# A change to a kernel

A Trainium2 kernel in Tile. Each change is traced through the code before it is run; then its result is given, and at the end why.

## The inputs

From the reference program:

~~~python
D_MODEL = 1024
BATCH = 1
SEQ = 2048
DEPTH = 1
GRID_W = 64
NA_W = D_MODEL // 2
NA_HEAD_DIM = 64
NA_HEADS = NA_W // NA_HEAD_DIM
NA_KH = 8
NA_KW = 16
ML_W = D_MODEL // 2
ML_HEADS = 4
ML_HEAD_DIM = ML_W // ML_HEADS
MIX_W = NA_W + ML_W
ML_CHUNK = 64
CONV_W = 5
EPS = 1e-6
IN_SPLITS = (NA_W,) * 4 + (ML_W,) * 5 + (ML_HEADS,) * 4
IN_W = 4 * NA_W + 5 * ML_W + 4 * ML_HEADS
HEAD_DIM = 64
MIX_WIDTH = D_MODEL
FOURIER_WIDTH = MIX_WIDTH // 2
ATTN_WIDTH = MIX_WIDTH - FOURIER_WIDTH
N_FOURIER_GROUPS = FOURIER_WIDTH // HEAD_DIM
N_SLOTS = ATTN_WIDTH // HEAD_DIM
DILATED_CONFIGS = ((128, 1), (512, 4), (2048, 16))
N_CFG = len(DILATED_CONFIGS)
N_ATTN_HEADS = N_SLOTS * N_CFG
QKV_WIDTH = N_ATTN_HEADS * HEAD_DIM
IN_WIDTH = 2 * FOURIER_WIDTH + 3 * QKV_WIDTH + ATTN_WIDTH
SPLIT_POINTS = tuple(int(p) for p in np.cumsum([FOURIER_WIDTH, FOURIER_WIDTH, QKV_WIDTH, QKV_WIDTH, QKV_WIDTH]))
NORM_EPS = 1e-6
MASK_VALUE = -1e30
_drawn_inputs = setup_inputs
def setup_inputs(seed=0):
    out = dict(first_inputs(seed))
    for name, value in second_inputs(seed + 1).items():
        if name != "x":
            out[name + "_2"] = value
    return out
def setup_inputs(seed=0):
    import zlib
    import numpy as np
    out = dict(_drawn_inputs(seed))
    spreads = {}
    factors = {'b_ada': 3.652,
     'norm_w': 2.731,
     'conv_b': 8.0,
     'rpb': 8.0,
     'ml_norm_w': 3.635,
     'norm_w_2': 6.355,
     'q_norm_w_2': 8.0,
     'k_norm_w_2': 8.0}
    for name, (base, spread) in spreads.items():
        noise = np.random.default_rng([zlib.crc32(name.encode()), seed]).standard_normal(out[name].shape)
        drawn = base * np.exp(spread * noise) if base else spread * noise
        out[name] = __import__('jax').numpy.asarray(drawn.astype(out[name].dtype))
    for name, factor in factors.items():
        out[name] = (out[name] * factor).astype(out[name].dtype)
    return out
~~~

## The kernel

This version passes the check below. Parts that the changes do not touch are left out, as marked.

~~~python
from contextlib import ExitStack
import numpy as np
import concourse.bass as bass
import concourse.tile as tile
from concourse import bass_isa, mybir
from concourse._compat import with_exitstack
F32 = mybir.dt.float32
F16 = mybir.dt.float16
BF = mybir.dt.bfloat16
I32 = mybir.dt.int32
AF = mybir.ActivationFunctionType
OP = mybir.AluOpType
AX = mybir.AxisListType
PSUM = bass.MemoryType.PSUM
T = 2048
D = 1024
NT = T // 128
KT = D // 128
EPS = 1e-6
# ... lines 20 to 24 left out
def merge(*streams):
    streams = [list(x) for x in streams if x]
    total = [sum(c for c, _ in x) or 1.0 for x in streams]
    done = [0.0] * len(streams)
    pos = [0] * len(streams)
    out = []
    while True:
        best = None
        for i, x in enumerate(streams):
            if pos[i] < len(x):
                f = (done[i] + 0.5 * x[pos[i]][0]) / total[i]
                if best is None or f < best[0]:
                    best = (f, i)
        if best is None:
            return out
        i = best[1]
        out.append(streams[i][pos[i]])
        done[i] += streams[i][pos[i]][0]
        pos[i] += 1
# ... lines 44 to 51 left out
class Arena:
# ... lines 53 to 55 left out
    def take(self, want, top=False):
        n = -(-want // 32) * 32
        fit = [i for i, (o, m) in enumerate(self.free) if m >= n]
        if not fit:
            raise MemoryError(f"{n} words, free {self.free}")
        i = fit[-1 if top else 0]
        o, m = self.free[i]
        if m == n:
            self.free.pop(i)
        else:
            self.free[i] = (o, m - n) if top else (o + n, m - n)
        return Buf(self, o + m - n if top else o, n, want)
# ... lines 68 to 81 left out
    def done(self):
        self.a.give(self.o, self.n)
class Ring:
    def __init__(self, arena, n, words):
        self.all = arena.take(n * words)
        o = self.all.o
        self.b = [Buf(arena, o + i * words, words) for i in range(n)]
        self.i = -1
    def next(self):
        self.i += 1
        return self.b[self.i % len(self.b)]
    def done(self):
        self.all.done()
@with_exitstack
def tile_kernel(ctx: ExitStack, tc: tile.TileContext, A, out):
    nc = tc.nc
    pe, act, dve, pool, sp = nc.tensor, nc.scalar, nc.vector, nc.gpsimd, nc.sync
    big = ctx.enter_context(tc.tile_pool(name="big", bufs=1))
    sm = ctx.enter_context(tc.tile_pool(name="sm", bufs=4))
    dram = ctx.enter_context(tc.tile_pool(name="dram", bufs=1, space=bass.MemoryType.DRAM))
# ... lines 102 to 108 stand in the diff
        if name in DBG:
            return DBG[name]
        return dram.tile(shape, dt, name=name)
    vh_d = dbuf("vh_d", [T, 1024], F16)
    o_na = dbuf("o_na", [T, 512])
    y_d = dbuf("y_d", [T, D])
# ... lines 115 to 117 left out
    ub_d = dbuf("ub_d", [8, T])
    gate_d = dbuf("gate_d", [1, D])
    x2_d = dbuf("x2_d", [T, D])
# ... lines 121 to 128 stand in the diff
        return ps.tile([128, 512], F32, tag="pt", name="pt", bufs=2)
    def st():
        return wk.tile([128, 512], F32, tag="st", name="st", bufs=3)
    def sq_dump():
        return st().bitcast(BF)
    def mm(o, l, r, first, last, **k):
        LAST[0] = pe.matmul(o, lhsT=l, rhs=r, start=first, stop=last, **k)
    def mark(s):
        MARKS.append((s, LAST[0].ins.name))
    def stt(o, a, s, b, op0, op1, e=None):
        (e or dve).scalar_tensor_tensor(o, a, s, b, op0=op0, op1=op1)
    def tt(o, a, b, op, e=None):
        (e or dve).tensor_tensor(out=o, in0=a, in1=b, op=op)
    def ts(o, a, s1, s2, op0, op1=None, e=None):
        if op1 is None:
            (e or dve).tensor_scalar(o, a, s1, None, op0=op0)
        else:
            (e or dve).tensor_scalar(o, a, s1, s2, op0=op0, op1=op1)
    def bcast(ap, n=128):
        return bass.AP(tensor=ap.tensor, offset=ap.offset, ap=[[0, n]] + [list(p) for p in ap.ap])
    def small(tag, n, bufs=2, dt=F32):
        return sm.tile([128, n], dt, tag=tag, name=tag, bufs=bufs)
    def tiles(ap):
        return ap.rearrange("(t p) c -> p t c", p=128)
    def const(name, shape, src):
        t = big.tile(shape, src.dtype, name=name)
        sp.dma_start(out=t, in_=src)
# ... lines 156 to 177 stand in the diff
        ts(m, am, lo, 1e30, OP.max, OP.min)
        ts(p.bitcast(I32), m.bitcast(I32), 0x7F800000, None, OP.bitwise_and)
        ts(s_out.bitcast(I32), p.bitcast(I32), -1, (254 + up) << 23, OP.mult, OP.add)
        ts(u_out, p, 2.0 ** -up, None, OP.mult)
    class WUnit:
        def __init__(self, src, cols, uh, mult=None, rows=None):
            self.src, self.cols, self.uh, self.mult, self.rows = src, cols, uh, mult, rows
            self.n = sum(n for _, n in cols)
        def load(self):
            self.raw = ar.take(KT * self.n, True)
            self.rv = self.raw.t[:, :KT * self.n].rearrange("p (k n) -> p k n", n=self.n)
            v = self.src.rearrange("(k p) c -> p k c", p=128)
            o = 0
            for c0, n in self.cols:
                sp.dma_start(out=self.rv[:, :, o:o + n], in_=v[:, :, c0:c0 + n])
                o += n
        def prep(self):
            step = min(KT, max(1, 1024 // self.n))
            ch = [(k, min(KT, k + step)) for k in range(0, KT, step)]
            L = []
            def begin():
                self.am = small("am", 8)
            L.append(begin)
            for i, (a, b) in enumerate(ch):
# ... lines 202 to 208 stand in the diff
                    else:
                        dve.tensor_reduce(out=self.am[:, a:b], in_=v, axis=AX.X, op=OP.max,
                                          apply_absolute_value=True)
                L.append(f)
            def scale():
                m, r = small("wm", 1), small("wr", 1)
                n = len(ch)
                if self.rows is not None:
                    n = KT
                    tt(self.am, self.am, self.rows[1], OP.mult)
                dve.tensor_reduce(out=m, in_=self.am[:, :n], axis=AX.X, op=OP.max)
                pool.partition_all_reduce(r, m, 128, bass_isa.ReduceOp.max)
                self.s, self.u, self.c = small("ws", 1, 4), small("wu", 1, 4), small("wc", 1, 8)
                if self.rows is None:
                    self.mx = small("wx", 1, 4)
                    dve.tensor_copy(out=self.mx, in_=r)
                pow2(r, self.s, self.u, 14)
                if self.uh is None:
                    dve.tensor_copy(out=self.c, in_=self.u)
                elif isinstance(self.uh, float):
# ... lines 229 to 253 left out
        def stream(self):
            return [(0.01, self.load), (8.0, lambda: None)] + self.prep()
        def now(self):
            self.load()
            run(self.prep())
        def done(self):
            self.pair.done()
    def run(L):
        for _, f in L:
            f()
    def mm_list(kind, a, w, c0, c1):
# ... lines 265 to 270 left out
        for k in range(KT):
            wh, wl = w.hi[:, k, c0:c1], w.lo[:, k, c0:c1]
            hh, hl = HP[:, 0, k, sl], HP[:, 1, k, sl]
# ... lines 274 to 278 left out
    def group(kind, a, w, evac, c0=0, c1=None, parts=3):
        box = {}
        L = []
        per = 24 // parts
        n = 512 if kind == "ch" else (c1 or w.n) - c0
        for q in range(parts):
            def f(q=q):
                if q == 0:
                    box["p"] = pj()
                o = box["p"][:, :n]
                ops = mm_list(kind, a, w, c0, c1 or w.n)
                for i in range(per * q, per * q + per):
                    mm(o, ops[i][0], ops[i][1], i == 0, i == 23)
                if q == parts - 1:
                    evac(a, box["p"][:, :n])
            L.append((per * (n / 2.4 + 2.5), f))
        return L
    def tok_groups(w, evac, c0=0, c1=None, ts_=range(NT)):
# ... lines 297 to 301 left out
        sp.dma_start_transpose(out=dst, in_=src)
    def put_h(t, hh):
        turn(HP.rearrange("p s k n -> p (s k) n")[:, :, 128 * t:128 * t + 128], hh.rearrange("p s c -> p (s c)"))
# ... lines 305 to 310 left out
        sp.dma_start(out=xt[t], in_=A["x"][t * 128:(t + 1) * 128, :])
# ... lines 312 to 315 left out
    sp.dma_start(out=badb.t[:, :2048], in_=bcast(A["b_ada"][0:2048]))
    sp.dma_start(out=nwb.t[:, :1024], in_=bcast(A["norm_w"]))
    uh1 = big.tile([128, 1], F32, name="uh1")
    W = {}
# ... lines 320 to 339 left out
        act.activation(sq_dump(), xt[t], AF.Square, accum_out=ssq[:, t:t + 1])
        rsqrt(rx[:, t:t + 1], ssq[:, t:t + 1], 1.0 / D, EPS)
    def rows_build(t):
# ... lines 343 to 345 left out
        hh = hhr.next().h.rearrange("p (s c) -> p s c", s=2)
# ... lines 347 to 351 left out
    csil = big.tile([128, 8], F32, name="csil")
    ce = small("ce", 8, 1)
    act.activation(ce, ccol, AF.Exp, scale=-1.0)
# ... lines 355 to 362 left out
        sp.dma_start(out=ad[:, :2048], in_=A["w_ada"][k * 128:(k + 1) * 128, 0:2048])
# ... lines 364 to 381 left out
    act.activation(arow, arow, AF.Copy, scale=s1_)
    act.activation(brow_, brow_, AF.Copy, scale=s1_)
# ... lines 384 to 386 left out
    hhr = Ring(ar, 2, 1024)
# ... lines 388 to 391 left out
        sp.dma_start(out=r, in_=bcast(b_in[col:col + 256]))
        return r
    def v_evac(w, row, dst, c0):
        def f(t, p):
            s = st()[:, :w.n]
            stt(s, p, w.c, row, OP.mult, OP.add)
            sp.dma_start(out=dst[t * 128:(t + 1) * 128, c0:c0 + w.n], in_=s)
        return f
    LN = 14 * float(np.log(2.0))
    class Na:
# ... lines 402 to 425 left out
        def project(self, g):
            L = []
            for i in range(2):
                def evac(g, p, i=i):
                    s = st()
                    act.activation(s, p, AF.Identity, scale=self.c[:, i:i + 1], bias=self.b[:, i:i + 1])
                    d = (self.q, self.k)[i].h.rearrange("p (s t) -> p s t", s=2)
                    sl = slice(512 * g, 512 * g + 512)
                    dve.tensor_copy(out=d[:, 0, sl], in_=s)
                    tt(d[:, 1, sl], s, d[:, 0, sl], OP.subtract)
                L += group("ch", g, W["qk", self.p], evac, 128 * i, 128 * i + 128)
            return L
        def load(self):
# ... lines 439 to 460 left out
        def steps(self):
            S = {}
# ... lines 463 to 469 left out
            def a(i):
                R0, n, inner, c = geo(i)
                sp_ = [p2(), p2()]
                for x, y in ((0, 0), (0, 1), (1, 0)):
                    for n0, n1 in ((0, 512), (512, n)):
                        if n1 <= n0:
                            continue
                        for h in range(2):
                            hs = slice(64 * h, 64 * h + 64)
                            mm(sp_[h][:, n0:n1], q[hs, x, 128 * i:128 * i + 128],
                               kk[hs, y, 64 * R0 + n0:64 * R0 + n1], x + y == 0, x == 1)
                for h in range(2):
                    sc, nm, sm_ = scr.next().t, small("nm", 2, 6), small("sme", 1, 8)
                    b = self.bt[h].t
                    bb = b[:, 1024:1600] if inner else b[:, 64 * c:64 * c + 512]
                    dve.tensor_tensor_reduce(out=sc[:, :n], in0=sp_[h][:, :n], in1=bb, op0=OP.add, op1=OP.min,
                                             accum_out=nm[:, 0:1], scale=self.nu, scalar=3e38)
# ... lines 487 to 493 stand in the diff
                    S[i, h] = (PT, sm_)
            def c(h):
                def f(i):
                    R0, n, inner, cc = geo(i)
                    PT, sm_ = S.pop((i, h))
                    o = pt()
                    nt = -(-n // 128)
                    for t in range(nt):
                        kp = min(128, n - 128 * t)
                        for x, y in ((0, 0), (0, 1), (1, 0)):
                            mm(o[:, 0:64], PT[0:kp, 5 * x + t, :], self.V4[0:kp, R0 // 2 + t, h, y],
                               t + x + y == 0, t == nt - 1 and x == 1)
                    rs = small("rs", 1, 4)
                    dve.reciprocal(rs, sm_)
                    if h == 0:
                        S["o", i] = wk.tile([128, 134], F32, tag="o2", name="os", bufs=4)
                    os_ = S["o", i]
                    ts(os_[:, 64 * h:64 * h + 64], o[:, 0:64], rs, nvu, OP.mult, OP.mult)
                    if h == 1:
                        sp.dma_start(out=o_na[128 * i:128 * i + 128, 128 * self.p:128 * self.p + 128],
                                     in_=os_[:, 0:128])
                return f
            return pipeline(list(range(NT)), [(0, 1450, a), (1, 440, c(0)), (1, 440, c(1))])
        def done(self):
            for s in [self.q, self.k, self.v] + self.bt:
                s.done()
# ... lines 520 to 522 left out
    sp.dma_start(out=rv, in_=bcast(b_in[1024:1536]))
# ... lines 524 to 534 left out
        sp.dma_start(out=vh_d[t * 128:(t + 1) * 128, :].rearrange("p (h s d) -> p h s d", h=8, s=2), in_=o)
# ... lines 536 to 541 left out
    for t in range(NT):
        def nxt(t=t):
# ... lines 544 to 560 left out
    scr, phr, ptr = Ring(ar, 4, 576), Ring(ar, 3, 640), Ring(ar, 4, 640)
# ... lines 562 to 564 left out
    def gate_groups():
# ... lines 566 to 569 left out
        def evac(t, p):
            stt(G[:, 16 * t:16 * t + 16], p, W["g"].c, grow, OP.mult, OP.add)
        L = [(1.0, pre)]
        for t in range(NT):
            L += group("tok", t, W["g"], evac, parts=1)
        return L
    def mv_groups(i):
        box = {}
        def evac(t, p):
            if "r" not in box:
                box["r"] = v_evac(W["mv", i], brow(3072 + 256 * i), v_ml, 256 * i)
            box["r"](t, p)
        return tok_groups(W["mv", i], evac) + [(1.0, W["mv", i].done)]
    for p in range(4):
        if p < 3:
            fill = [(1.0, na[p + 1].pre)]
            for g in range(4):
                fill += na[p + 1].project(g)
            fill += [(1.0, W["qk", p + 1].done)]
            if p < 2:
                nx = W["qk", p + 2].stream()
            else:
                nx = W["mv", 0].stream()
# ... lines 593 to 599 stand in the diff
            W["qk", 0].done()
        na[p].done()
    mark("ml0")
    for b_ in (scr, phr, ptr):
        b_.done()
    scr, ptr = Ring(ar, 4, 516), Ring(ar, 2, 512)
    gsl = ar.take(1200)
    ubr, cnb = Ring(ar, 2, 512), ar.take(516)
    G = gsl.t[:, 0:288]
    COL = gsl.t[:, 288:800].rearrange("p (q n h d) -> p q n h d", q=4, n=NT, h=4)
# ... lines 610 to 612 left out
    class Ml:
        def __init__(self, h):
            self.h = h
        def project(self):
            w, h = W["mq", self.h], self.h
            L = []
            def pre():
                self.qk = [ar.take(2064), ar.take(2064)]
                for s in self.qk:
# ... lines 622 to 630 left out
            for i in range(2):
                def evac(g, p, i=i):
                    act.activation(self.qk[i].t[:, 2 + 512 * g:514 + 512 * g], p, AF.Identity, scale=w.c,
                                   bias=bmqk[:, 4 * i + h:4 * i + h + 1])
# ... lines 635 to 651 left out
        def tr(self):
# ... lines 653 to 659 left out
            def f(g):
                p = pt()
                for j in range(4):
                    c0 = 128 * (4 * g + j)
                    pe.transpose(p[:, 128 * j:128 * j + 128], self.qk[1].t[:, c0:c0 + 128], ident)
                act.activation(self.kt.t[:, 512 * g:512 * g + 512], p, AF.Copy, scale=128.0 ** -0.5)
# ... lines 666 to 668 left out
        def steps(self):
# ... lines 670 to 672 left out
            S = {}
# ... lines 674 to 679 left out
            def a(n):
# ... lines 681 to 687 left out
                for d in range(2):
                    c0 = 128 * ch[d]
# ... lines 690 to 707 left out
            def b(n):
# ... lines 709 to 711 left out
                X = buf[:, 256:514].rearrange("p (d e) -> p d e", d=2)
                cur = box.get("cn")
                new = cnb.t[:, 258 * (n % 2):258 * (n % 2) + 258].rearrange("p (d e) -> p d e", d=2)
                for d in range(2):
                    c0 = 128 * ch[d]
# ... lines 717 to 873 left out
    def gate_tanh(key, col0, dst, full):
        def one(i):
            box = {}
            w = W[key, i]
            def evac(t, p):
                if "r" not in box:
                    box["r"] = brow(col0 + 256 * i)
                z = st()
                stt(z[:, 0:256], p, w.c, box["r"], OP.mult, OP.add)
                act.activation(z[:, 256:512], z[:, 0:256], AF.Tanh, scale=0.5)
                o = z[:, 256:512]
                if full:
                    stt(z[:, 0:256], o, 1.0, z[:, 0:256], OP.add, OP.mult)
                    o = z[:, 0:256]
                sp.dma_start(out=dst[128 * t:128 * t + 128, 256 * i:256 * i + 256], in_=o)
            return tok_groups(w, evac) + [(1.0, w.done)]
        return one
    def na_gate(i):
        box = {}
        w = W["nz", i]
        def evac(t, p):
            if t == 0:
                box["r"] = brow(1536 + 256 * i)
            sl = slice(128 * t, 128 * t + 128)
            z, o = st(), rows2.next().t
            sp.dma_start(out=o, in_=o_na[sl, 256 * i:256 * i + 256])
            stt(z[:, 0:256], p, w.c, box["r"], OP.mult, OP.add)
            act.activation(z[:, 256:512], z[:, 0:256], AF.Tanh, scale=0.5)
            stt(z[:, 0:256], z[:, 256:512], 1.0, z[:, 0:256], OP.add, OP.mult)
            stt(o, z[:, 0:256], 0.5, o, OP.mult, OP.mult)
            sp.dma_start(out=y_d[sl, 256 * i:256 * i + 256], in_=o)
        return tok_groups(w, evac) + [(1.0, w.done)]
# ... lines 906 to 908 left out
    run(gate_groups() + [(1.0, W["g"].done)])
    run(merge(ml[0].project(), gate_rows(), W["o", 0].stream()))
    mark("ml")
    run(merge(og(0), ml[0].tr(), W["o", 1].stream()))
    plan = [
        merge(og(1), W["mq", 1].stream()) + merge(ml[1].project(), W["z", 0].stream()),
# ... lines 915 to 921 stand in the diff
        others = [plan[h]]
        if h:
            run(ml[h].tr())
            others.append(ml[h - 1].post())
        run(merge(ml[h].steps(), *others))
# ... lines 927 to 953 stand in the diff
    stt(nw2a, nw2, -1.0, nw2, OP.mult, OP.max)
    def unit2(cols):
        return WUnit(w2, cols, UH2, rows=(nw2, nw2a))
    class Mix:
# ... lines 958 to 963 stand in the diff
            pow2(am, s, u, 14)
            yy = self.yy.next().h.rearrange("p (s c) -> p s c", s=2)
            act.activation(yy[:, 0], y, AF.Copy, scale=s)
# ... lines 967 to 984 stand in the diff
    fnb = ar.take(1024)
    fnr = fnb.t
    sp.dma_start(out=fnr, in_=bcast(A["final_norm_w"]))
    mark("p10")
    xr, yr = Ring(ar, 5, 1024), Ring(ar, 2, 1024)
    yyr, ytr, hhr = Ring(ar, 1, 1024), Ring(ar, 2, 1024), Ring(ar, 1, 1024)
    mix = Mix(wo, yyr, ytr)
    X = {}
    def res(ap, e):
        return ap[128 * e:128 * e + 128]
    def o_loady(t):
        y = yr.next().t[:, :1024]
        sp.dma_start(out=y, in_=res(y_d, t))
        X[t] = y
    def o_split(t):
        mix.split(t, X.pop(t))
# ... lines 1001 to 1023 stand in the diff
        sp.dma_start(out=res(u_d, t), in_=s)
    def u_group(t):
# ... lines 1026 to 1040 stand in the diff
        o = 512 * c + 128 * p
        uw.append(unit2([(1024 + o, 128), (2560 + o, 128), (4096 + o, 128)]))
    uw[0].load()
    KS, VS = 2.0 ** 11, 2.0 ** -20
    C1, C2, C3 = (float(np.cos(2 * np.pi * j / 16)) for j in (1, 2, 3))
    ftb = ar.take(2944)
    sp.dma_start(out=ftb.t, in_=A["ftab"])
# ... lines 1048 to 1051 left out
    ABs = ar.take(1024)
# ... lines 1053 to 1055 left out
    ab = ar.take(512)
    cs_t = ab.t[:, 0:256]
    sp.dma_start(out=cs_t, in_=A["dft64"])
    wf = ab.t[:, 256:512].rearrange("p (t d) -> p t d", d=64)
    sp.dma_start(out=wf, in_=A["w_fourier_2"].rearrange("(t p) d -> p t d", p=128))
    for ct in range(4):
        p = pt()
        mm(p[:, 0:64], cs_t[:, 0:128], wf[:, ct], True, True)
        mm(p[:, 64:128], cs_t[:, 128:256], wf[:, ct], True, True)
        for g in range(2):
            gs_ = slice(64 * g, 64 * g + 64)
            dve.tensor_copy(out=AA[gs_, ct, 64 * g:64 * g + 64], in_=p[gs_, 0:64])
            ts(BB[gs_, ct, 64 * g:64 * g + 64], p[gs_, 64:128], -1.0, None, OP.mult)
    ab.done()
# ... lines 1070 to 1077 stand in the diff
        def steps(self):
            ct = self.ct
            Ls = []
            B = {}
            def blk(x, j0, j1=None):
                return x[:, 128 * j0:128 * (j0 + 1 if j1 is None else j1)]
            def load():
                self.U = ar.take(2048)
                B["U"] = self.U.t
                sp.dma_start(out=self.U.t.rearrange("p (t c) -> p t c", t=NT),
                             in_=tiles(u_d)[:, :, 128 * ct:128 * ct + 128])
            Ls.append((1, load))
            def s1():
                self.G = ar.take(2048)
                B["G"] = self.G.t
                U, G_ = B["U"], B["G"]
                tt(blk(G_, 0, 8), blk(U, 0, 8), blk(U, 8, 16), OP.add)
                tt(blk(U, 8, 16), blk(U, 0, 8), blk(U, 8, 16), OP.subtract)
            Ls.append((1000, s1))
            def s2():
                U, G_ = B["U"], B["G"]
                tt(blk(U, 0, 4), blk(G_, 0, 4), blk(G_, 4, 8), OP.add)
                tt(blk(U, 4, 8), blk(G_, 0, 4), blk(G_, 4, 8), OP.subtract)
                tt(blk(G_, 12, 14), blk(U, 0, 2), blk(U, 2, 4), OP.add)
                tt(blk(G_, 4), blk(U, 0), blk(U, 2), OP.subtract)
                tt(blk(G_, 0), blk(G_, 12), blk(G_, 13), OP.add)
                tt(blk(G_, 8), blk(G_, 12), blk(G_, 13), OP.subtract)
                tt(blk(G_, 12), blk(U, 1), blk(U, 3), OP.subtract)
                tt(blk(U, 0), blk(U, 5), blk(U, 7), OP.subtract)
                tt(blk(U, 1), blk(U, 5), blk(U, 7), OP.add)
                stt(blk(G_, 2), blk(U, 0), C2, blk(U, 4), OP.mult, OP.add)
                stt(blk(G_, 6), blk(U, 0), -C2, blk(U, 4), OP.mult, OP.add)
                stt(blk(G_, 10), blk(U, 1), C2, blk(U, 6), OP.mult, OP.add)
                stt(blk(G_, 14), blk(U, 1), C2, blk(U, 6), OP.mult, OP.subtract)
            Ls.append((2000, s2))
            def s3():
# ... lines 1114 to 1120 stand in the diff
                stt(e, p2_, C2, b0, OP.mult, OP.add)
                stt(f, p2_, -C2, b0, OP.mult, OP.add)
                ts(g, p3_, C3, None, OP.mult)
                stt(g, p1_, C1, g, OP.mult, OP.add)
                ts(h, p3_, -C1, None, OP.mult)
                stt(h, p1_, C3, h, OP.mult, OP.add)
                tt(blk(G_, 1), e, g, OP.add)
                tt(blk(G_, 7), e, g, OP.subtract)
                tt(blk(G_, 3), f, h, OP.add)
                tt(blk(G_, 5), f, h, OP.subtract)
            Ls.append((2000, s3))
            def s3b():
                U, G_ = B["U"], B["G"]
                q1, q2, q3 = (blk(U, j) for j in range(3, 6))
                b4 = blk(U, 12)
                e, f, g, h = (blk(U, j) for j in (9, 10, 11, 13))
                stt(e, q2, C2, b4, OP.mult, OP.add)
                stt(f, q2, C2, b4, OP.mult, OP.subtract)
# ... lines 1139 to 1148 left out
            def s4(k1):
                G_ = B["G"]
# ... lines 1151 to 1178 left out
            def s5(g):
                p = pt()
                for i in range(4):
                    c0 = 512 * g + 128 * i
# ... lines 1183 to 1195 left out
    class Dil:
# ... lines 1197 to 1202 left out
        def project(self):
            w = uw[self.i]
            Ls = []
            S = {}
            r, nb, L = self.r, self.nb, self.L
            nk = 128 if nb == 1 else 512
            def pre():
# ... lines 1210 to 1228 left out
                ts(s_, s_, KS, None, OP.mult)
                ts(self.b[:, :nk], self.b[:, :nk], s_, None, OP.mult)
                self.un = small("qbu", 2, 3)
                for h in range(2):
                    ts(self.un[:, h:h + 1], u_, -sg[h] / KS, None, OP.mult)
                self.vu = small("vu", 1, 3)
                ts(self.vu, w.c, 1.0 / VS, None, OP.mult)
                S["qr"] = qr
            Ls.append((1.0, pre))
            def evac(n, t, p):
                j = n % 4
                if j == 0:
                    S["qk"] = qk4r.next().t[:, :1024].rearrange("p (j c) -> p j c", j=4)
                    S["ss"] = small("ss16", 16)
                act.activation(S["qk"][:, j], p[:, 0:256], AF.Copy, scale=w.c)
                sq = st()[:, 0:256]
                act.activation(sq, p[:, 0:256], AF.Square, scale=w.c)
                v = p[:, 256:384].rearrange("p (h d) -> p h d", h=2)
                hi, lo = self.V4[:, n, :, 0], self.V4[:, n, :, 1]
                act.activation(hi, v, AF.Copy, scale=VS)
                stt(lo, v, VS, hi, OP.mult, OP.subtract)
# ... lines 1250 to 1272 stand in the diff
                e, n0 = divmod(512 * c, L)
                q0 = e * self.Lq + self.Lq - L + n0
                for h in range(2):
                    if r == 16:
                        d = self.Q[:, h, 512 * c:512 * c + 512]
                    else:
                        d = self.Q[:, h, q0:q0 + 512]
                    turn(d.rearrange("p (j n) -> p j n", j=4), o[:, 512 * h:512 * h + 512])
                turn(self.K[:, 4 * c:4 * c + 4].rearrange("p t x n -> p (t x) n"), o[:, 1024:2560])
                if nb > 1 and n0 + 512 == L:
                    q0 = e * self.Lq
# ... lines 1284 to 1290 stand in the diff
            r, L, nb = self.r, self.L, self.nb
            nw = 1 if nb == 1 else 2
            W_ = 128 * nw
            items = [(e, i) for e in range(r) for i in range(nb)]
            S = {}
            bs = self.b[:, :(128 if nb == 1 else 512)]
            def key_tiles(e, i):
                if nb == 1:
                    return [e]
                return [e * nb, e * nb + nb - 1] if i == 0 else [e * nb + i - 1, e * nb + i]
            def span(it, x, hs=slice(0, 128)):
                a = key_tiles(*it)
                if len(a) == 1:
                    return self.K[hs, a[0], x, :]
                return self.K[hs, a[0]:a[1] + 1:a[1] - a[0], x, :]
            def query(it, h, hs=slice(0, 128)):
# ... lines 1307 to 1317 stand in the diff
                    hs = slice(64 * h, 64 * h + 64)
                    mm(sv, query(it, h, hs), span(it, 2, hs), False, True)
# ... lines 1320 to 1326 stand in the diff
                for h in range(2):
                    co = W_ * h
                    act.activation(P[:, co:co + W_], P[:, co:co + W_], AF.Exp, scale=-1.0,
# ... lines 1330 to 1336 stand in the diff
            def c(it):
                e, i = it
                PT, o = S.pop(it)
                p = pt()
                kt = key_tiles(*it)
                for h in range(2):
                    ov = p[:, 64 * h:64 * h + 64]
                    for j, t in enumerate(kt):
                        for x, y in ((0, 0), (0, 1), (1, 0)):
                            mm(ov, PT[:, x, h, j], self.V4[:, t, h, y], j + x + y == 0, j == nw - 1 and x == 1)
                act.activation(o[:, 0:128], p[:, 0:128], AF.Copy, scale=self.vu)
                dst = a_d[self.c].rearrange("(l e) u c -> e l u c", e=r)[e, :, self.p, :]
                if nb == 1:
                    sp.dma_start(out=dst, in_=o[:, 0:132])
                elif i == 0:
                    sp.dma_start(out=dst[L - 64:L], in_=o[0:64, 0:132])
                    sp.dma_start(out=dst[0:64], in_=o[64:128, 0:132])
                else:
                    sp.dma_start(out=dst[128 * i - 64:128 * i + 64], in_=o[:, 0:132])
            return pipeline(items, [(0, 218 * nw, a), (2, 176 * nw, c)])
        def done(self):
            self.S.done()
# ... lines 1359 to 1388 left out
    def gf(i):
        cs = slice(256 * i, 256 * i + 256)
        def load(t):
            G2[t] = ffr.next().t
            sp.dma_start(out=G2[t], in_=f_d[128 * t:128 * t + 128, cs])
        def evac(t, p):
            s = G2.pop(t)
            z = silu2(wgf[i], p)
            stt(s, z, 0.5, s, OP.mult, OP.mult)
            sp.dma_start(out=y_d[128 * t:128 * t + 128, cs], in_=s)
# ... lines 1399 to 1416 left out
    mix = Mix(wo2, yyr, ytr)
    A3 = {}
    def f_load(t):
        sl = slice(128 * t, 128 * t + 128)
        x, y = xr.next().t, yr.next().t
        a3 = a3r.next().t.rearrange("p (c u n) -> p c u n", c=3, u=4)
        for c in range(3):
            sp.dma_start(out=a3[:, c], in_=a_d[c][sl])
        sp.dma_start(out=y[:, 0:512], in_=y_d[sl, 0:512])
        sp.dma_start(out=x, in_=x2_d[sl, :])
        X[t] = (x, y)
        A3[t] = a3
    def f_merge(t):
        a3 = A3[t]
        nm, ss = a3[:, :, :, 130:132], a3[:, :, :, 128:130]
        M = sm.tile([128, 4, 2], F32, tag="M", name="M", bufs=2)
        w = sm.tile([128, 3, 4, 2], F32, tag="mw", name="mw", bufs=2)
        d = sm.tile([128, 3, 4, 2], F32, tag="md", name="md", bufs=2)
        tt(M, nm[:, 0], nm[:, 1], OP.min)
        tt(M, M, nm[:, 2], OP.min)
        tt(w, M[:, None].to_broadcast([128, 3, 4, 2]), nm, OP.subtract)
        act.activation(w, w, AF.Exp)
        tt(d, w, ss, OP.mult)
        tt(M, d[:, 0], d[:, 1], OP.add)
        tt(M, M, d[:, 2], OP.add)
        dve.reciprocal(M, M)
        ts(M, M, 0.5, None, OP.mult)
# ... lines 1444 to 1450 stand in the diff
    def ga_group(t):
        for i in range(2):
            def evac(t, p, i=i):
                z = silu2(wga[i], p)
                o0 = A3[t][:, 0, 2 * i:2 * i + 2, 0:128]
                tt(X[t][1][:, 512 + 256 * i:768 + 256 * i].rearrange("p (u c) -> p u c", u=2),
                   z.rearrange("p (u c) -> p u c", u=2), o0, OP.mult)
            run(group("tok", t, wga[i], evac))
    def f_split(t):
        mix.split(t, X[t][1])
    def f_out(t):
        x, y = X.pop(t)
        sp.dma_start(out=out[128 * t:128 * t + 128, :], in_=x)
    f_load(0)
    run(pipeline(list(range(NT)), [
        (0, 1, lambda t: f_load(t + 1) if t + 1 < NT else None), (0, 1, f_merge), (0, 1, ga_group),
        (0, 1, f_split),
        (1, 1, lambda t: mix.mul(t, 0, X[t][0])), (1, 1, lambda t: mix.mul(t, 1, X[t][0])), (1, 1, f_out)]))
def _tables():
# ... lines 1470 to 1506 left out
    ss = np.block([[np.sin(th), z], [z, np.sin(th)]]) * nrm
# ... lines 1508 to 1542 left out
~~~

## The check

Each version is built for the chip and then run in the instruction-level simulator with its race detector on. The run must end, and the outputs must be finite and agree with the reference within bounds. A version can fail by a data race, a semaphore race, a deadlock, NaN or inf, wrong values, a read of memory that it has not written, or a refusal by the build. The simulator fills memory that was never written with NaN and refuses most reads of bytes that still belong to an earlier tile. Tile gives a tile its slot at its first write; tiles of one tag take their slots in the order in which the code first writes them, while other ready work may be reordered; a deadlock over slots is found when the kernel is built. The race detector takes semaphore waits and drains, with what follows from them, as order. Queue order serves between TensorE's matmuls and transposes, except in the row-tile case below; on another engine it does not order a compute instruction's write after an earlier compute instruction's read, whatever the distance. It also counts as data races, when nothing orders them, two engines on one PSUM bank and 32-partition quadrant, reads included; two matmuls from different row tiles of one tiling mode into one bank and quadrant; and two Pool instructions in which different Q7 cores both read or both write the same 16 partitions, the cores being counted from each operand's start partition. A wait on an engine's compute instruction covers its earlier compute instructions. Most reads of SBUF or PSUM bytes last written under another tensor's name are refused, padding included.

## Change 1, to the kernel above

~~~diff
--- before.py
+++ after.py
@@ -102,7 +102,7 @@
     wk = ctx.enter_context(tc.tile_pool(name="wk", bufs=2))
     psx = ctx.enter_context(ExitStack())
     ps = psx.enter_context(tc.tile_pool(name="ps1", bufs=1, space=PSUM))
-    AW = 32128
+    AW = 32064
     ar = Arena(big.tile([128, AW], F32, name="arena"), AW)
     HP = big.tile([128, 2, KT, T], F16, name="hp")
     def dbuf(name, shape, dt=F32):
@@ -121,8 +121,9 @@
     u_d = dbuf("u_d", [T, 512])
     f_d = dbuf("f_d", [T, 512])
     a_d = [dbuf(f"a_d{c}", [T, 4, 132]) for c in range(3)]
+    npj = 2
     def pj():
-        return ps.tile([128, 512], F32, tag="pj", name="pj", bufs=2)
+        return ps.tile([128, 512], F32, tag="pj", name="pj", bufs=npj)
     def p2():
         return ps.tile([128, 1024], F32, tag="s", name="s", bufs=2)
     def pt():
@@ -156,22 +157,28 @@
         return t
     def col8(name, src):
         return const(name, [128, src.shape[0] // 128], src.rearrange("(j p) -> p j", p=128))
-    def rsqrt(dst, var, scale, eps, e=None):
-        e = e or dve
+    RC = 1.0 / (0.0703125 * 0.375)
+    def rsqrt(dst, var, scale, eps):
         n = dst.shape[-1]
         v, a, b = (small(f"r{x}{n}", n) for x in "vab")
         i = small(f"ri{n}", n, 2, I32)
-        ts(v, var, scale, eps, OP.mult, OP.add)
+        if isinstance(eps, float):
+            ts(v, var, scale * RC * RC, eps * RC * RC, OP.mult, OP.add)
+        else:
+            stt(v, var, scale * RC * RC, eps, OP.mult, OP.add)
         ts(i, v.bitcast(I32), 1, None, OP.logical_shift_right)
-        ts(i, i, -1, 0x5F3759DF, OP.mult, OP.add)
-        cur = i.bitcast(F32)
-        for it in range(3):
-            nxt = dst if it == 2 else b
-            tt(a, cur, cur, OP.mult, e)
-            tt(a, a, v, OP.mult, e)
-            ts(a, a, -0.5, 1.5, OP.mult, OP.add, e)
-            tt(nxt, a, cur, OP.mult, e)
-            cur = nxt
+        ts(i, i, -1, 0x5F3759DF - (1 << 31), OP.mult, OP.add)
+        y = i.bitcast(F32)
+        for z, c, d in ((a, -10.0 / 3, 5.0), (dst, None, -64.0 / 3)):
+            if n == 1:
+                stt(b, y, v, y, OP.mult, OP.mult)
+            else:
+                tt(b, y, y, OP.mult)
+                tt(b, b, v, OP.mult)
+            if c is not None:
+                stt(b, b, c, b, OP.add, OP.mult)
+            stt(z, b, d, y, OP.add, OP.mult)
+            y = z
     def pow2(am, s_out, u_out, up, lo=1e-30):
         n = am.shape[-1]
         m, p = small(f"pw{n}", n, 4), small(f"pp{n}", n, 4)
@@ -202,7 +209,7 @@
                 def f(i=i, a=a, b=b):
                     v = self.rv[:, a:b]
                     if self.mult is not None:
-                        tt(v, v, self.mult()[:, None, :].to_broadcast([128, b - a, self.n]), OP.mult)
+                        tt(v, v, self.mult()[:, None, :].to_broadcast([128, b - a, self.n]), OP.mult, pool)
                     if self.rows is None:
                         dve.tensor_reduce(out=self.am[:, i:i + 1], in_=v, axis=AX.XY, op=OP.max,
                                           apply_absolute_value=True)
@@ -487,7 +494,7 @@
                     ts(nm[:, 1:2], nm[:, 0:1], LN, None, OP.add)
                     act.activation(sc[:, :n], sc[:, :n], AF.Exp, scale=-1.0, bias=nm[:, 1:2], accum_out=sm_)
                     Q = phr.next().h.rearrange("p (s n) -> p s n", s=2)
-                    dve.tensor_copy(out=Q[:, 0, :n], in_=sc[:, :n])
+                    act.activation(Q[:, 0, :n], sc[:, :n], AF.Copy)
                     tt(Q[:, 1, :n], sc[:, :n], Q[:, 0, :n], OP.subtract)
                     PT = ptr.next().h.rearrange("p (x n) -> p x n", n=128)
                     turn(PT, Q.rearrange("p s n -> p (s n)"))
@@ -593,7 +600,26 @@
             run(merge(na[p].steps(), merge(fill, nx) + na[p + 1].load()))
         else:
             rows_ = Ring(ar, 2, 256)
-            fill = merge(mv_groups(0), W["mv", 1].stream())
+            gate_b = ar.take(1024)
+            gate = gate_b.t
+            sp.dma_start(out=gate, in_=bcast(A["b_ada"][2048:3072]))
+            def gate_half(i):
+                gs = [ar.take(512) for _ in range(KT)]
+                def load():
+                    for k, g_ in enumerate(gs):
+                        c0 = 2048 + 512 * i
+                        sp.dma_start(out=g_.t, in_=A["w_ada"][128 * k:128 * k + 128, c0:c0 + 512])
+                def mul():
+                    p_ = pj()
+                    for k, g_ in enumerate(gs):
+                        mm(p_, csil[:, k:k + 1].to_broadcast([128, 128]), g_.t, k == 0, k == KT - 1)
+                        g_.done()
+                    tt(gate[:, 512 * i:512 * i + 512], gate[:, 512 * i:512 * i + 512], p_, OP.add)
+                return [(1.0, load), (7000.0, mul)]
+            gl = [gate_half(i) for i in range(2)]
+            wo = [WUnit(A["w_out"], [(256 * i, 256)], None, lambda i=i: gate[:, 256 * i:256 * i + 256])
+                  for i in range(4)]
+            fill = merge(mv_groups(0), W["mv", 1].stream(), gl[0] + gl[1])
             fill += merge(mv_groups(1), W["g"].stream() + W["mq", 0].stream())
             run(merge(na[p].steps(), fill))
         if p == 0:
@@ -915,7 +941,7 @@
         merge(zg(0), W["z", 1].stream()) + merge(zg(1), W["mq", 2].stream())
         + merge(ml[2].project(), W["mq", 3].stream()),
         merge(ml[3].project(), W["nz", 0].stream()),
-        merge(na_gate(0), W["nz", 1].stream()) + na_gate(1),
+        merge(na_gate(0), W["nz", 1].stream()) + merge(na_gate(1), wo[0].stream() + wo[1].stream()),
     ]
     rows2 = Ring(ar, 2, 256)
     for h in range(4):
@@ -927,27 +953,8 @@
     for b in (gsl, ubr, cnb, scr, ptr, rows_, rows2):
         b.done()
     mark("p10prep")
-    gs = [ar.take(2048) for _ in range(4)]
-    for i, s in enumerate(gs):
-        sp.dma_start(out=s.t.rearrange("p (k c) -> p k c", k=2),
-                     in_=A["w_ada"][256 * i:256 * i + 256, 2048:3072].rearrange("(k p) c -> p k c", p=128))
-    gp = p2()
-    for half in range(2):
-        for k in range(KT):
-            c0 = (k % 2) * 1024 + 512 * half
-            mm(gp[:, 512 * half:512 * half + 512], csil[:, k:k + 1].to_broadcast([128, 128]),
-               gs[k // 2].t[:, c0:c0 + 512], k == 0, k == KT - 1)
-    gate_b = ar.take(1024)
-    gate = gate_b.t
-    sp.dma_start(out=gate, in_=bcast(A["b_ada"][2048:3072]))
-    tt(gate, gate, gp, OP.add)
-    for s in gs:
-        s.done()
-    wo = [WUnit(A["w_out"], [(512 * i, 512)], None, lambda i=i: gate[:, 512 * i:512 * i + 512]) for i in range(2)]
-    wo[0].load()
     run(ml[3].post())
-    run(wo[0].prep())
-    wo[1].now()
+    run(wo[2].stream() + wo[3].stream())
     gate_b.done()
     UH2 = 2.0 ** -9
     nw2a = big.tile([128, 8], F32, name="nw2a")
@@ -958,6 +965,9 @@
         def __init__(self, ws, yy, yt):
             self.ws, self.yy, self.yt = ws, yy, yt
             self.S = {}
+            self.wc = small("mixc", len(ws), 1)
+            for i, w in enumerate(ws):
+                dve.tensor_copy(out=self.wc[:, i:i + 1], in_=w.c)
         def split(self, t, y):
             am, s, u = small("yam", 1), small("ys", 1, 3), small("yu", 1, 4)
             dve.tensor_reduce(out=am, in_=y, axis=AX.X, op=OP.max, apply_absolute_value=True)
@@ -967,18 +977,22 @@
             stt(yy[:, 1], y, s, yy[:, 0], OP.mult, OP.subtract)
             yt = self.yt.next().h.rearrange("p (s k n) -> p s k n", s=2, k=KT)
             turn(yt.rearrange("p s k n -> p (s k) n"), yy.rearrange("p s c -> p (s c)"))
-            self.S[t] = (yt, u)
-        def mul(self, t, i, x):
-            yt, u = self.S[t]
-            w = self.ws[i]
+            c = small("yc", len(self.ws), 4)
+            ts(c, self.wc, u, None, OP.mult)
+            self.S[t] = (yt, c)
+        def mul(self, t, j, x):
+            yt, c = self.S[t]
+            n = self.ws[0].n
             p = pj()
-            for k in range(KT):
-                mm(p, yt[:, 0, k, :], w.hi[:, k, :], k == 0, False)
-                mm(p, yt[:, 0, k, :], w.lo[:, k, :], False, False)
-                mm(p, yt[:, 1, k, :], w.hi[:, k, :], False, k == KT - 1)
-            c = small("yc", 1, 4)
-            tt(c, u, w.c, OP.mult)
-            stt(x[:, 512 * i:512 * i + 512], p, c, x[:, 512 * i:512 * i + 512], OP.mult, OP.add)
+            for i in range(512 * j // n, 512 * (j + 1) // n):
+                w = self.ws[i]
+                o = p[:, n * i - 512 * j:n * (i + 1) - 512 * j]
+                for k in range(KT):
+                    mm(o, yt[:, 0, k, :], w.hi[:, k, :], k == 0, False)
+                    mm(o, yt[:, 0, k, :], w.lo[:, k, :], False, False)
+                    mm(o, yt[:, 1, k, :], w.hi[:, k, :], False, k == KT - 1)
+                xs = x[:, n * i:n * (i + 1)]
+                stt(xs, o, c[:, i:i + 1], xs, OP.mult, OP.add)
     w2 = A["w_in_2"]
     wu = unit2([(0, 512)])
     wu.now()
@@ -1001,23 +1015,27 @@
     def o_loadx(t):
         X[t] = xr.next().t[:, :1024]
         sp.dma_start(out=X[t], in_=res(A["x"], t))
+    eps2 = big.tile([128, 2], F32, name="eps2")
+    dve.memset(eps2[:, 0:1], EPS * RC * RC)
+    dve.memset(eps2[:, 1:2], EPS * RC * RC * UH2 * UH2)
     def o_norm(t):
-        x = X[t]
-        s1, r1 = small("s1", 1), small("r1", 1)
-        act.activation(sq_dump(), x, AF.Square, accum_out=s1)
-        rsqrt(r1, s1, 1.0 / D, EPS, dve)
-        stt(x, x, r1, fnr, OP.mult, OP.mult)
-        sp.dma_start(out=res(x2_d, t), in_=x)
-    def o_h(t):
-        x = X.pop(t)
-        s2, r2 = small("s2", 1), small("r2", 1)
-        act.activation(sq_dump(), x, AF.Square, accum_out=s2)
-        rsqrt(r2, s2, 1.0 / D, EPS, dve)
-        ts(r2, r2, 1.0 / UH2, None, OP.mult)
-        hh = hhr.next().h.rearrange("p (s c) -> p s c", s=2)
-        act.activation(hh[:, 0], x, AF.Copy, scale=r2)
-        stt(hh[:, 1], x, r2, hh[:, 0], OP.mult, OP.subtract)
-        put_h(t, hh)
+        s, r = small("s12", 2), small("r12", 2)
+        if t in (0, NT):
+            dve.memset(s, 1.0)
+        if t < NT:
+            act.activation(sq_dump(), X[t], AF.Square, accum_out=s[:, 0:1])
+        if t:
+            act.activation(sq_dump(), X[t - 1], AF.Square, scale=UH2, accum_out=s[:, 1:2])
+        rsqrt(r, s, 1.0 / D, eps2)
+        if t < NT:
+            stt(X[t], X[t], r[:, 0:1], fnr, OP.mult, OP.mult)
+            sp.dma_start(out=res(x2_d, t), in_=X[t])
+        if t:
+            x = X.pop(t - 1)
+            hh = hhr.next().h.rearrange("p (s c) -> p s c", s=2)
+            act.activation(hh[:, 0], x, AF.Copy, scale=r[:, 1:2])
+            stt(hh[:, 1], x, r[:, 1:2], hh[:, 0], OP.mult, OP.subtract)
+            put_h(t - 1, hh)
     def u_evac(t, p):
         s = st()
         act.activation(s, p, AF.Copy, scale=wu.c)
@@ -1026,15 +1044,15 @@
         run(group("tok", t, wu, u_evac))
     run(pipeline(list(range(NT)), [
         (0, 1, o_loady), (2, 1, o_loadx), (1, 1, o_split), (5, 1, u_group),
-        (2, 1, lambda t: mix.mul(t, 0, X[t])), (2, 1, lambda t: mix.mul(t, 1, X[t])),
-        (3, 1, o_h), (2, 1, o_norm)]))
+        (2, 1, lambda t: mix.mul(t, 0, X[t])), (2, 1, lambda t: mix.mul(t, 1, X[t])), (2, 1, o_norm),
+        (3, 1, lambda t: o_norm(NT) if t == NT - 1 else None)]))
     for w in wo + [wu]:
         w.done()
     for r in (xr, yr, yyr, ytr, hhr, fnb):
         r.done()
     mark("four")
-    qk4r, ops, ub0 = Ring(ar, 1, 1024), Ring(ar, 1, 1280), ar.take(7936)
-    scr, phr, ptr = Ring(ar, 3, 512), Ring(ar, 2, 512), Ring(ar, 3, 512)
+    qk4r, ops, ub0 = Ring(ar, 2, 1024), Ring(ar, 1, 1280), ar.take(7936)
+    scr, phr, ptr = Ring(ar, 2, 512), Ring(ar, 2, 512), Ring(ar, 3, 512)
     uw = []
     for i in range(12):
         c, p = divmod(i, 4)
@@ -1070,8 +1088,9 @@
     run(uw[0].prep())
     psx.close()
     ps = psx.enter_context(tc.tile_pool(name="ps2", bufs=1, space=PSUM))
+    npj = 3
     def p1():
-        return ps.tile([128, 512], F32, tag="s1", name="s1", bufs=4)
+        return ps.tile([128, 512], F32, tag="s1", name="s1", bufs=3)
     class Four:
         def __init__(self, ct):
             self.ct = ct
@@ -1114,7 +1133,7 @@
                 U, G_ = B["U"], B["G"]
                 for n in range(1, 4):
                     tt(blk(U, n - 1), blk(U, 8 + n), blk(U, 16 - n), OP.subtract)
-                    tt(blk(U, n + 2), blk(U, 8 + n), blk(U, 16 - n), OP.add)
+                    tt(blk(U, n + 2), blk(U, 8 + n), blk(U, 16 - n), OP.add, pool)
                 p1_, p2_, p3_ = (blk(U, j) for j in range(3))
                 b0, b4 = blk(U, 8), blk(U, 12)
                 e, f, g, h = (blk(U, j) for j in (9, 10, 11, 13))
@@ -1250,23 +1269,28 @@
                 dve.tensor_reduce(out=S["ss"][:, 4 * j:4 * j + 4], in_=sq.rearrange("p (h d) -> p h d", d=64),
                                   axis=AX.X, op=OP.add)
                 if j == 3:
-                    rr = small("rr16", 16)
-                    rsqrt(rr, S["ss"], 1.0 / 64, EPS)
-                    kc = rr.rearrange("p (j x) -> p j x", x=4)[:, :, 2:4]
-                    ts(kc, kc, KS, None, OP.mult)
-                    split(n // 4, S["qk"], rr)
-            def split(c, qk, rr):
+                    S["qk", n // 4] = S["qk"], S["ss"]
+            def norm(c):
+                qk, ss = S["qk", c]
+                rr = small("rr16", 16)
+                rsqrt(rr, ss, 1.0 / 64, EPS)
+                kc = rr.rearrange("p (j x) -> p j x", x=4)[:, :, 2:4]
+                ts(kc, kc, KS, None, OP.mult)
                 h16 = qk.rearrange("p j (h d) -> p (j h) d", d=64)
                 tt(h16, h16, rr[:, :, None].to_broadcast([128, 16, 64]), OP.mult)
-                q, k = qk[:, :, 0:128], qk[:, :, 128:256]
+                q = qk[:, :, 0:128]
                 tt(q, q, S["qr"][:, None, :].to_broadcast([128, 4, 128]), OP.mult)
-                o = ops.next().h
+            def split_q(c):
+                q = S["qk", c][0][:, :, 0:128].rearrange("p j (h d) -> p j h d", d=64)
+                S["o", c] = o = ops.next().h
                 oq = o[:, 0:1024].rearrange("p (h j x d) -> p j h x d", h=2, j=4, x=2)
-                ok = o[:, 1024:2560].rearrange("p (j x d) -> p j x d", j=4, d=64)
-                q, k = (x.rearrange("p j (h d) -> p j h d", d=64) for x in (q, k))
                 for h in range(2):
                     act.activation(oq[:, :, h, h], q[:, :, h], AF.Copy)
                     tt(oq[:, :, h, 1 - h], q[:, :, h], oq[:, :, h, h], OP.subtract)
+            def split_k(c):
+                k = S["qk", c][0][:, :, 128:256].rearrange("p j (h d) -> p j h d", d=64)
+                o = S["o", c]
+                ok = o[:, 1024:2560].rearrange("p (j x d) -> p j x d", j=4, d=64)
                 act.activation(ok[:, :, 0:4:2], k, AF.Copy)
                 act.activation(ok[:, :, 1:4:2], k, AF.Copy)
                 tt(ok[:, :, 4:6], k, ok[:, :, 0:4:2], OP.subtract)
@@ -1284,7 +1308,13 @@
                     pool.tensor_copy(out=self.Q[:, :, q0:q0 + 64], in_=self.Q[:, :, q0 + L:q0 + L + 64])
             for e in range(r):
                 for n in range(nb):
-                    Ls += group("tok", (e + 128 * r * n, r), w, lambda t, p, n=e * nb + n: evac(n, t, p))
+                    t = e * nb + n
+                    Ls += group("tok", (e + 128 * r * n, r), w, lambda _, p, n=t: evac(n, _, p))
+                    for d, f in ((4, norm), (5, split_q), (6, split_k)):
+                        if t >= d and (t - d) % 4 == 0:
+                            Ls.append((1.0, lambda f=f, c=(t - d) // 4: f(c)))
+            for f in (norm, split_q, split_k):
+                Ls.append((1.0, lambda f=f: f(3)))
             Ls.append((1.0, w.done))
             return Ls
         def steps(self):
@@ -1307,11 +1337,12 @@
                 q0 = it[0] * self.Lq + 128 * it[1]
                 return self.Q[hs, h, q0:q0 + 128]
             def a(it):
-                s = [p1(), p1()]
+                sb = p1()
+                s = [sb[:, 0:W_], sb[:, W_:2 * W_]]
                 o = wk.tile([128, 134], F32, tag="o2", name="o2", bufs=4)
                 P = scr.next().t
                 for h in range(2):
-                    sv = s[h][:, 0:W_]
+                    sv = s[h]
                     if nw == 2:
                         sv = sv.rearrange("p (t n) -> p t n", t=2)
                     mm(sv, query(it, h), span(it, h), True, False)
@@ -1320,7 +1351,7 @@
                 var = 256 if nb > 1 and it[1] == 0 else 0
                 for h in range(2):
                     co = W_ * h
-                    dve.tensor_tensor_reduce(out=P[:, co:co + W_], in0=s[h][:, 0:W_], in1=bs[:, var:var + W_],
+                    dve.tensor_tensor_reduce(out=P[:, co:co + W_], in0=s[h], in1=bs[:, var:var + W_],
                                              op0=OP.add, op1=OP.min, accum_out=o[:, 130 + h:131 + h],
                                              scale=self.un[:, h:h + 1], scalar=3e38)
                 ts(o[:, 132:134], o[:, 130:132], LN, None, OP.add)
@@ -1330,7 +1361,7 @@
                                    bias=o[:, 132 + h:133 + h], accum_out=o[:, 128 + h:129 + h])
                 Q = phr.next().h[:, :4 * W_].rearrange("p (s n) -> p s n", s=2)
                 dve.tensor_copy(out=Q[:, 0], in_=P[:, :2 * W_])
-                tt(Q[:, 1], P[:, :2 * W_], Q[:, 0], OP.subtract)
+                tt(Q[:, 1], P[:, :2 * W_], Q[:, 0], OP.subtract, pool)
                 PT = ptr.next().h[:, :4 * W_].rearrange("p (x n) -> p x n", n=128)
                 turn(PT, Q.rearrange("p s n -> p (s n)"))
                 S[it] = (PT.rearrange("p (s h j) n -> p s h j n", s=2, h=2), o)
@@ -1444,7 +1475,7 @@
         tt(w, w, M[:, None].to_broadcast([128, 3, 4, 2]), OP.mult)
         for c in range(3):
             o = a3[:, c, :, 0:128].rearrange("p u (h d) -> p u h d", h=2)
-            tt(o, o, w[:, c, :, :, None].to_broadcast([128, 4, 2, 64]), OP.mult)
+            tt(o, o, w[:, c, :, :, None].to_broadcast([128, 4, 2, 64]), OP.mult, dve if c == 0 else pool)
         o0 = a3[:, 0, :, 0:128]
         tt(o0, o0, a3[:, 1, :, 0:128], OP.add)
         tt(o0, o0, a3[:, 2, :, 0:128], OP.add)
~~~

### Trace

1. Hunks in order.
- `AW` 32128→32064 words.
- `npj` sets the `pj` bufs.
- `rsqrt` rewritten, `eps` may be a tile.
- `WUnit.prep` multiply and four other `tt` moved to `pool`; the Na `Q[:,0]` copy moved to `act`.
- Gate computation moved into `p == 3` (`gate_b`, `gl`, tag `pj`); `wo` becomes 4×256 columns, streamed in `plan[3]` and after `post`.
- `Mix`: `wc` (tag `mixc`), `yc`, two groups per `pj` bank.
- `o_norm` and `o_h` fused; `eps2`, `s12`, `r12` are new.
- `qk4r` 1→2, `scr` 3→2.
- ps2: `pj` 3, `s1` 3.
- Dil: `norm`/`split_q`/`split_k` deferred; both heads in one `p1` bank.

2. `rsqrt` arithmetic. The seed constant is `0x5F3759DF - (1 << 31)`, about −5.5e8. Then i = magic − (v>>1) − 2^31, a negative int32 whose bits are the usual seed with the sign bit set, so y0 = −y. The fp32 ALU rounds at about 64 to 128 ulp, harmless in a seed.
- First pass, b = v·y²: z = ((b−10/3)·b+5)·y0. At b=1 this is (8/3)·y0. The polynomial is 8/3·(15/8 − 5b/4 + 3b²/8), the third-order step, so a = −(8/3)·Y with Y = v^-½.
- Second pass: b = 64/9·β, and (b − 64/3) = −(128/9)(1.5 − β/2). Times a gives +(1024/27)·Y = 37.926·Y.
- RC = 1/0.0263672 = 37.926. Since v carries RC², Y = true/RC and dst = true, positive.
- Error: seed 3.4% → 2.5e³ ≈ 1e-4 → 1.5e² ≈ 1.5e-8.
- For n==1, `stt(b, y, v, y, mult, mult)` uses fp32 `v` as pointer scalar, which is legal. The arithmetic holds.

3. `o_norm` by trips. Is any column of `s` read unwritten? At t=0 the memset gives column 1 the value 1.0 and `accum_out` writes column 0. At t=16 the memset covers column 0 and `X[15]` gives column 1. In the middle trips both columns come from activations.
- Column 1 = UH2²·Σx², eps column 1 = EPS·RC²·UH2², so r = rsqrt/UH2, the old `r2`.
- `X[t-1]` was normalised in `o_norm(t-1)`, same lag, earlier item. `u_group` at lag 5 follows `put_h(t)` issued at lag 3.
- `xr` has 5 slots and each is live two ticks.
- If the memset seeded the accumulator, Σx² ≈ 1024-scale would shift by 1; the `s1` of the passing code was written by `accum_out` into a fresh tile, so it overwrites.

4. Shared banks in `Mix.mul`. With n=256, j=0 gives i=0,1 at columns 0:256 and 256:512; j=1 gives i=2,3 at the same offsets.
- Group i ends and its `stt` is traced before group i+1 starts. The Trainium skill page "PSUM — Partial Sum Buffer" states that a starting matmul clears written-bits over the bank but not the data, so only open groups are harmed. None is open here.
- The DVE read of 0:256 against PE writes of 256:512 is a same-bank pair within one tile, which Tile serialises.
- With n=512 (`wo2`, if unchanged) the range gives i=j.
- `mixc` bufs=1 is used by two `Mix` objects; all readers of the first (`split`) precede the second. `yc` has 4 slots for a lag of 1.

5. Dil `a`: both heads in `sb`. W_ ≤ 256, so 2·W_ ≤ 512 columns fit one bank. The groups run one after the other: h=0 opens with `True`, ends with `span(it, 2, hs)`, then h=1 opens.
- Do row tiles clash? The last matmul of h=0 uses partitions 0:64, that of h=1 uses partitions 64:128. These are K=64 row tiles (0) and (64) of one tiling mode.
- Before the change they wrote `s[0]` and `s[1]`, separate tiles and so separate banks. Now both write `sb`, all four quadrants.
- Between them stand `mm(sv, query(it, h), span(it, h), True, False)` at K=128 and one unprinted context line. Both reduces sit in the later loop, so no DVE instruction and no semaphore wait lies between.
- Tile gives two TensorE instructions queue order only. The check counts "two matmuls from different row tiles of one tiling mode into one bank and quadrant" as a race, and queue order does not serve across row tiles. The intervening 128-row matmul is neither a wait nor a drain.
- The printed lines therefore show an unordered pair, from the first item onward.

6. PSUM space. ps1 is unchanged: 2+4+2 = 8 banks. ps2: `pj` 3 + `s1` 3 + `pt` 2 = 8 banks, as before (2+4+2). `npj = 3` rebinds a variable of `tile_kernel` that the closure reads, and the pool is new.

7. `gate_half` and the arena. Both `gl` entries call `ar.take(512)` eight times at construction: 8192 words, plus 1024 for `gate_b`, which stays held until `gate_b.done()`. `g_.done()` follows the matmul that reads it, and `gate` is complete during p=3, long before `wo[0].prep`. `wo[0]` and `wo[1]` each add a 2048-word raw buffer and a pair during `plan[3]`. The live total depends on left-out sizes and cannot be formed.

8. Pool moves. All operands are SBUF. Each starts at partition 0 over 128 partitions, so core k always touches partitions 16k..16k+15 and no two cores share a slice.
- s3, n=1: DVE writes U0 from U9, U15; pool writes U3.
- n=2: U1, U4. n=3: U2, U5.
- Later DVE writes to U9..U11 and U13 follow the pool reads through Tile's dependencies.
- The f16 operand of `Q[:,1]` is an ordinary elementwise dtype; the Trainium skill does not say more on mixed dtypes there.

9. Deferred Dil stages. Chunk c is stored at t=4c+3. `norm(c)` runs after t=4c+4, `split_q` after 4c+5, `split_k` after 4c+6. For c=2 these are 12, 13, 14; c=3 runs in the tail loop.
- `qk4r` slot c%2 is rewritten at t=4c+8, after its last read.
- `ss16` has 2 bufs, and chunk c+2 begins after `norm(c)`.
- The `ops` slot is retaken at 4c+9, after `split_k(c)`.
- `scr` with 2 slots: `P` is written and consumed inside `a`.

10. Weighing. Numerics, ring depths and bank counts close. An arena overflow at build would come first but cannot be shown from the printed lines. The fault that follows from the code is step 5: row tiles 0 and 64 writing one `sb` bank with only queue order between them. The forecast is a data race reported in the first Dil `a` step.

Verdict before the run: it fails with a data race (chance of passing: 30 in 100).

### Result

The version failed with a data race.

~~~text
PsumBankConflict: PSUM bank conflict (core 0): PE WRITE(s1_19067) and the earlier PE WRITE(s1_19067) both use PSUM bank 3, partitions 0-31, and nothing orders them: the earlier instruction is PE instruction #21461 and engine PE is only synchronized with PE instructions through #21379. PSUM collision: two Tensor Engine matmuls from different row tiles (stationary operands at SBUF partitions 0 and 64, tiling mode 64x128) write the same PSUM bank quadrant (partitions 0-127 and 0-127) without ordering. The PE array runs different row tiles of one tiling mode concurrently; on trn2 this is NRT error 1004 (PSUM_COLLISION) at 4 or more fp32 columns per matmul and silently wrong sums at 1-2 columns.
Prior Instruction I-19070 :  PE Matmult out=[dt.float32@s1_19067_set:[[512, 128], [1, 256]]] in=[dt.float16@arena_69_set+11520:[[64128, 64], [5760, 2], [1, 128]], dt.float16@arena_69_set+6656:[[64128, 64], [1, 128]]] start_tensor_calc=False stop_tensor_calc=True tile_size=(64, 128) tile_position=(0, 0) ldweights=False 
Current Instruction I-19072 :  PE Matmult out=[dt.float32@s1_19067_set+256:[[512, 128], [1, 256]]] in=[dt.float16@arena_69_set+4115712:[[64128, 64], [5760, 2], [1, 128]], dt.float16@arena_69_set+4112960:[[64128, 64], [1, 128]]] start_tensor_calc=False stop_tensor_calc=True tile_size=(64, 128) tile_position=(64, 0) ldweights=False  update:S[PE_49]+=19
~~~

## Trying a fix

Step 5 found it: I-19070 (tile_position (0, 0)) and I-19072 ((64, 0), offset 256) write s1_19067, PSUM bank 3, unordered. A wait between the heads is needed; head 0's reduce, traced before head 1's matmuls, supplies it and keeps `sb` shared.

~~~diff
--- before.py
+++ after.py
@@ -1349,6 +1349,5 @@
                     hs = slice(64 * h, 64 * h + 64)
                     mm(sv, query(it, h, hs), span(it, 2, hs), False, True)
-                var = 256 if nb > 1 and it[1] == 0 else 0
-                for h in range(2):
+                    var = 256 if nb > 1 and it[1] == 0 else 0
                     co = W_ * h
                     dve.tensor_tensor_reduce(out=P[:, co:co + W_], in0=s[h], in1=bs[:, var:var + W_],
~~~

Head 0's reduce waits for its 64-row matmul; head 1's first matmul waits for that reduce, because Tile serialises two engines on one bank of a tile. The order then covers I-19070 before I-19072. `Mix.mul` relies on the same ordering. Slots, columns and values stay as they were. The remaining risk is a later fault that this error hid, in the Dil stages or the Pool moves of `f_merge`. Chance of passing: 83 in 100.

The patched version passed the check.

The run confirms that the patched version passes the whole check; it was not run on a chip. The patch cures the fault: a DVE read that needs head 0's result now stands between the two row tiles, and both heads keep one `sb` bank. Head 1's matmuls now wait for head 0's reduce; in change 1 that reduce was traced after them on the same bank, so the patch loses no overlap of the two. The pass does not prove any other hunk alone.

## Why change 1 failed

The check's rule decides it, and the Trainium skill page "PSUM — Partial Sum Buffer" agrees: different row tiles may not use one bank at once, software must order them, and disjoint columns do not help. Before the change, `s = [p1(), p1()]` protected these lines with one bank per head.

If the two writes overlap on a chip, message and page give error 1004 at 4 or more columns; whether the matmul between keeps them apart is not run.

The trace in hindsight. Step 5 decided it.

Step 5 is false in "stand `mm(sv, query(it, h), span(it, h), True, False)` at K=128 and one unprinted context line": the hunk ends at that `mm`, and the printed code continues directly with `hs = slice(...)`, so no line is unprinted. Step 1 is false in "four other `tt`": besides the `WUnit.prep` multiply the diff gives `pool` to three `tt` lines, the sum in `s3`, `Q[:, 1]` in Dil `a` and the product in `f_merge` (there only for `c` 1 and 2).

Step 7's doubt is settled: the build found arena space, since the run reached the simulator and the patched version passed. Steps 4 (`wo2` width) and 7 rested on left-out lines, and step 3's claim that `accum_out` overwrites rested on the passing code.

To carry over. When a change packs several matmul outputs into one PSUM tile to save banks, check the start partitions of each matmul's operands: matmuls from different row tiles of one tiling mode (here 0:64 and 64:128) must not write one bank and quadrant unless a semaphore wait or a drain orders them, even on disjoint columns.
